# A change to a kernel

A Trainium2 kernel in raw Bass. Each change is traced through the code before it is run; then its result is given, and at the end why.

## The inputs

From the reference program:

~~~python
D_MODEL = 1024
BATCH = 1
SEQ = 512
DEPTH = 1
HG_HEADS = 8
HG_DK = 128
HG_DV = D_MODEL // HG_HEADS
HG_KW = HG_HEADS * HG_DK
HG_VW = HG_HEADS * HG_DV
CHUNK = 64
CV_WIDTH = D_MODEL
CV_GROUPS = 8
CONV_K = 3
PROJ_WIDTHS = (HG_KW, HG_KW, HG_VW, HG_VW, CV_WIDTH, CV_WIDTH, CV_WIDTH, D_MODEL, D_MODEL)
PROJ_W = sum(PROJ_WIDTHS)
SPLIT_IDX = tuple(int(v) for v in np.cumsum(PROJ_WIDTHS)[:-1])
N_KEYS = 128
N_EXPERTS = N_KEYS * N_KEYS
PK_HEADS = 8
PK_DKEY = 256
PK_HALF = PK_DKEY // 2
PK_TOPK = 16
PEER_BLOCK = 128
PLE_DIM = 256
LN_EPS = 1e-5
RMS_EPS = 1e-6
ALPHA = (2.0 * DEPTH) ** 0.25
BETA = (8.0 * DEPTH) ** -0.25
kernel_name = "hybrid_hgrn2_shortconv_peer_deepnorm"
_drawn_inputs = setup_inputs
def setup_inputs(seed: int = 0) -> dict:
    key = jax.random.key(seed)
    ks = jax.random.split(key, 20)
    f32 = jnp.float32
    nrm = lambda k, shape, s: jax.random.normal(k, shape, f32) * s
    return {
        "x": nrm(ks[0], (BATCH, SEQ, D_MODEL), 1.0),
        "p": nrm(ks[1], (DEPTH, BATCH, SEQ, PLE_DIM), 1.0),
        "w_in": nrm(ks[2], (DEPTH, D_MODEL, PROJ_W), D_MODEL ** -0.5),
        "lb_param": nrm(ks[3], (DEPTH + 1, HG_KW), 0.5),
        "hg_norm_g": 1.0 + nrm(ks[4], (DEPTH, HG_VW), 0.02),
        "conv_w": nrm(ks[5], (DEPTH, CONV_K, CV_WIDTH), CONV_K ** -0.5),
        "conv_b": nrm(ks[6], (DEPTH, CV_WIDTH), 0.02),
        "w_branch_a": nrm(ks[7], (DEPTH, HG_VW, D_MODEL), BETA * HG_VW ** -0.5),
        "w_branch_b": nrm(ks[8], (DEPTH, CV_WIDTH, D_MODEL), BETA * CV_WIDTH ** -0.5),
        "w_out": nrm(ks[9], (DEPTH, D_MODEL, D_MODEL), BETA * D_MODEL ** -0.5),
        "ln1_g": 1.0 + nrm(ks[10], (DEPTH, D_MODEL), 0.02),
        "ln1_b": nrm(ks[11], (DEPTH, D_MODEL), 0.02),
        "pk_w_q": nrm(ks[12], (DEPTH, D_MODEL, PK_HEADS * PK_DKEY), D_MODEL ** -0.5),
        "pk_sub_keys": nrm(ks[13], (DEPTH, PK_HEADS, 2, N_KEYS, PK_HALF), PK_HALF ** -0.5),
        "pk_u": nrm(ks[14], (DEPTH, N_EXPERTS, D_MODEL), D_MODEL ** -0.5),
        "pk_v": nrm(ks[15], (DEPTH, N_EXPERTS, D_MODEL), BETA),
        "ln2_g": 1.0 + nrm(ks[16], (DEPTH, D_MODEL), 0.02),
        "ln2_b": nrm(ks[17], (DEPTH, D_MODEL), 0.02),
        "ple_w_gate": nrm(ks[18], (DEPTH, D_MODEL, D_MODEL), D_MODEL ** -0.5),
        "ple_w_proj": nrm(ks[19], (DEPTH, PLE_DIM, D_MODEL), PLE_DIM ** -0.5),
    }
def setup_inputs(seed=0):
    import zlib
    import numpy as np
    out = dict(_drawn_inputs(seed))
    spreads = {}
    factors = {'hg_norm_g': 5.348, 'conv_b': 4.018, 'ln2_g': 3.176, 'ln2_b': 3.194}
    for name, (base, spread) in spreads.items():
        noise = np.random.default_rng([zlib.crc32(name.encode()), seed]).standard_normal(out[name].shape)
        drawn = base * np.exp(spread * noise) if base else spread * noise
        out[name] = __import__('jax').numpy.asarray(drawn.astype(out[name].dtype))
    for name, factor in factors.items():
        out[name] = (out[name] * factor).astype(out[name].dtype)
    return out
~~~

## The kernel

This version passes the check below. Parts that the changes do not touch are left out, as marked.

~~~python
from contextlib import ExitStack
import concourse.bass as bass
import numpy as np
from concourse import mybir
P = 128
F32 = mybir.dt.float32
F32R = mybir.dt.float32r
U32 = mybir.dt.uint32
ALU = mybir.AluOpType
ACT = mybir.ActivationFunctionType
AX_X = mybir.AxisListType.X
CW = 2 * P
def build(nc, x, x_t, p_t, w_in, vec_cols, w_branch_a, w_branch_b, w_out,
          ln1_g, ln1_b, pk_w_q, sub_keys_t, pk_uv, ln2_g, ln2_b, ple_w_gate, ple_w_proj, out):
    SEQ, D = x.shape[1], x.shape[2]
    TB = SEQ // P
    KT = D // P
# ... lines 18 to 20 left out
    PKH = sub_keys_t.shape[1] // 2
    NK = sub_keys_t.shape[2]
# ... lines 23 to 25 left out
    PLE = p_t.shape[2] * P
    UV, DR = 6, 4
    ITEMS = TB * PKH
    BLOCK_ROWS = TOPK * PKH
    ROWS = TOPK * ITEMS
    PIECES = [(0, 1), (1, TB)]
    xf = x.rearrange("a (b p) d -> p (a b) d", p=P)
    ctx = ExitStack()
    with ctx:
        K = 1024
        at = nc.sbuf_base + (-nc.sbuf_base) % 64
        def place(name, shape, dt, offset):
            return nc.alloc_sbuf_tensor_at(name, [P] + shape, dt, offset=offset)
# ... lines 39 to 43 left out
        o_w = o_ring + 48 * K
        o_conv = o_w + 16 * K
        o_misc = o_conv + 2 * (SEQ - P + 8) * 4
        x0_sb = place("x0_sb", [D], F32, o_x0)
        x1_sb = place("x1_sb", [TB - 1, D], F32, o_w)
        def x_of(b):
            return x0_sb[:] if b == 0 else x1_sb[:, b - 1, :]
        oT = place("oT", [KT, SEQ], F32, o_mix)
        ycT = place("ycT", [KT, SEQ], F32, o_mix + 16 * K)
        gaT = place("gaT", [KT, SEQ], F32, o_mix + 32 * K)
        gbT = place("gbT", [KT, SEQ], F32, o_mix + 48 * K)
        xTh = place("xTh", [KT, SEQ], F32R, o_xt)
# ... lines 56 to 61 stand in the diff
            return place(name, shape, dt, offset)
        e_pos = scratch("e_pos", [2, SEQ], o_mix + 32 * K)
        qe = scratch("qe", [2, SEQ], o_mix + 36 * K)
        ke = scratch("ke", [2, SEQ], o_mix + 40 * K)
        kend = scratch("kend", [2, SEQ], o_mix + 44 * K)
        og_silu = scratch("og_silu", [2, SEQ], o_mix + 48 * K)
        vT_sb = scratch("vT_sb", [SEQ], o_mix + 52 * K)
# ... lines 69 to 72 left out
        o_sq = scratch("o_sq", [SEQ], o_mix + 62 * K)
        z0 = o_ring
        sg_pos = scratch("sg_pos", [SEQ], z0)
        sg_neg = scratch("sg_neg", [SEQ], z0 + 2 * K)
        log_f = scratch("log_f", [SEQ], z0 + 4 * K)
        bcum = scratch("bcum", [SEQ], z0 + 6 * K)
        tail_e = scratch("tail_e", [SEQ], z0 + 8 * K)
        e_neg = scratch("e_neg", [SEQ], z0 + 10 * K)
        sg_og = scratch("sg_og", [SEQ], z0 + 12 * K)
        chunk_mask = scratch("chunk_mask", [SEQ], z0 + 14 * K)
        rms_ln = scratch("rms_ln", [SEQ], z0 + 16 * K)
        rms_r = scratch("rms_r", [SEQ], z0 + 18 * K)
# ... lines 85 to 92 left out
        ZQ = 4
# ... lines 94 to 115 left out
        keysT = place("keysT", [PKH * 2, NK], F32, o_raw + 3 * 8 * K)
# ... lines 117 to 119 left out
        ln2_gain, ln2_bias = place("ln2_gain", [D], F32, o_w + 12 * K), place("ln2_bias", [D], F32, o_x0)
# ... lines 121 to 127 left out
        x1T0 = ycT[:, :, 0:P]
        w_ple = place("w_ple", [PLE // P, D], F32, o_raw + 16 * K)
# ... lines 130 to 153 left out
        B = [psum[:, i, :] for i in range(8)]
        x_cur = psum[:, 2:4, :].rearrange("p a d -> p (a d)")
        def sem(name):
            return ctx.enter_context(nc.semaphore(name))
        x_in = [sem(f"x_in{b}") for b in range(TB)]
        zh_done, zl_done, zk_done = sem("zh_done"), sem("zl_done"), sem("zk_done")
# ... lines 160 to 166 stand in the diff
        xh_done, xl_done = sem("xh_done"), sem("xl_done")
        hi_done, lo_done, unit_done = sem("hi_done"), sem("lo_done"), sem("unit_done")
        f_sig, lnf_done, cum_done = sem("f_sig"), sem("lnf_done"), sem("cum_done")
        ep_done, en_done, dif_done, et_done = sem("ep_done"), sem("en_done"), sem("dif_done"), sem("et_done")
# ... lines 171 to 180 left out
        t_done = sem("t_done")
        t_dve, t_act = sem("t_dve"), sem("t_act")
        merged = sem("merged")
        keys_in = sem("keys_in")
# ... lines 185 to 195 left out
        gate_in, ple_in, ln2_in, p_in = sem("gate_in"), sem("ple_in"), sem("ln2_in"), sem("p_in")
# ... lines 197 to 203 left out
        def search_rows(i):
            if i == 1:
                return [k // 3 for k in range(STEPS)]
            if i == PKH:
                return [SCORE_ROW[0] + 2 + k // 2 for k in range(STEPS)]
            return [TOPK * (i - 2) + TOPK // 2 + k for k in range(STEPS)]
# ... lines 210 to 220 stand in the diff
        QUERY_ROW = [[Q0 + (n * 5 // 16 if h == 0 else 6 + n * 6 // 16 if h == 1 else 17 + 14 * (h - 2) + n * 9 // 16)
                      for n in range(2 * KT)] for h in range(PKH)]
        SCORE_ROW = [QUERY_ROW[h][-1] + 2 for h in range(PKH)]
        SEARCH = [(i, search_rows(i)) for i in range(1, ITEMS)]
        def shared(r):
            b, k = divmod(r, BLOCK_ROWS)
            if b == 0:
                if r <= OUT_ROW[-1]:
                    return True
                return r % 3 == 1 and r <= 120
            if b == 1:
# ... lines 232 to 238 stand in the diff
            return len([q for q in SHARED if q < BLOCK_ROWS * (b + 1)])
        def v_count(r):
            return r + 1 - len([q for q in SHARED if q <= r])
        def v_reader(r):
# ... lines 243 to 263 left out
        Q, FZ, IV, OG, CB, CC, CHH, GA, GB = range(9)
        A_SECT = [FZ, Q, IV, OG]
        A_UNITS = 4 * HEADS
        def unit_a(h, j):
            return 4 * h + j
        Z_PARTS = [(CHH, 0), (CC, 0), (CB, 0), (CHH, 1), (CC, 1), (CB, 1), (GA, 0), (GA, 1), (GB, 0), (GB, 1)]
        Z_BANK = [0, 1, 2, 0, 1, 2, 0, 1, 2, 0]
# ... lines 271 to 282 stand in the diff
            return raw_in[SLOT[name]], 16 * (names.index(name) + 1)
        def blocks(pc):
            return range(*PIECES[pc])
        USES, BANK = [], []
        def use(bk, *name):
            USES.append(name)
            BANK.append(bk)
        for m in range(len(Z_PARTS)):
            if m == 4:
                use(3, "ut", 0)
            if m == 5:
                use(6, "cbt", 0)
            if m == 7:
                use(7, "ut", 1)
            if m == 8:
                use(4, "cbt", 1)
            if m == 9:
                use(5, "branch0", 0)
            use(Z_BANK[m], "z", m)
        use(6, "branch0", 1)
        use(7, "branch0", 2)
        use(4, "branch0", 3)
        for kh in range(2):
# ... lines 306 to 320 stand in the diff
        USE = {name: n for n, name in enumerate(USES)}
        def by_vector_engine(u):
            if u[0] == "z":
                return Z_PARTS[u[1]][0] == CC
            if u[0] == "unit":
                return UNITS[u[1]][0] in (CC, CB)
            return u[0] in ("ut", "cbt", "branch0", "out0", "merge", "out")
        def bank(r):
            return BANK[r]
        def t_reader(r):
            vector = by_vector_engine(USES[r])
            n = len([u for u in USES[:r + 1] if by_vector_engine(u) == vector])
            return (t_dve if vector else t_act), n
        def z_read(n):
            m, kq = divmod(n, ZQ)
# ... lines 336 to 347 stand in the diff
                src = w_in[sect, pair] if isinstance(pair, int) else \
                    w_in[sect, bass.ds(pair, 1)].rearrange("a p k n -> p (a k) n")
                sp.dma_start(raw[:, slot], src).then_inc(raw_in[slot], 16)
            sp.dma_start(vecs[:], vec_cols).then_inc(vecs_in, 16)
            load(0, A_SECT[0], 0)
            for k in range(KT // 2):
                sp.dma_start(x_raw[:, 2 * k:2 * k + 2, :], x_t[:, 2 * k:2 * k + 2, :]).then_inc(xt_in[k], 16)
            for j in range(1, 4):
                load(j, A_SECT[j], 0)
            sp.dma_start(x0_sb[:], xf[:, 0, :]).then_inc(x_in[0], 16)
            with sp.Fori(1, HEADS // 2) as hp:
                for j in range(4):
# ... lines 360 to 366 stand in the diff
                        sp.wait_ge(lo_done, unit_a(HEADS - 1, 2 * m + i) + 1)
# ... lines 368 to 442 stand in the diff
            load_p(3)
            for i, (d0, d1) in enumerate(LAST_PARTS):
                sp.wait_ge(x3_done, TB + i)
                sp.dma_start(ov[:, TB - 1, d0:d1], x2[:, d0:d1]).then_inc(stored, 16)
            sp.wait_ge(stored, 16 * (TB + len(LAST_PARTS) - 1))
# ... lines 448 to 478 left out
        def _(act):
            def hi(n, s, kind_slot, half, loads):
                act.wait_ge(raw_in[kind_slot], 16 * loads)
# ... lines 482 to 545 left out
            def zh(n):
# ... lines 547 to 555 left out
                nc.scalar.activation(zw_hi[n % 4][:].rearrange("p k (a n) -> p a k n", a=2),
                                     raw[:, slots:slots + 2, 2 * kq:2 * kq + 2, :], ACT.Copy).then_inc(zh_done, 1)
            def z_out(m):
                sect, q = Z_PARTS[m]
                r = USE["z", m]
                act.wait_ge(t_done, r + 1)
# ... lines 562 to 564 left out
                elif sect == CHH:
                    if q > 0:
                        act.wait_ge(*t_reader(USE["z", 1]))
                    dst, f = ch_tok[:], ACT.Copy
                else:
                    if q > 0:
                        act.wait_ge(t_done, USE["cbt", 0] + 1)
                    dst, f = cb_tok[:], ACT.Copy
                nc.scalar.activation(dst, B[bank(r)][:], f).then_inc(t_act, 1)
# ... lines 574 to 614 left out
            def mix_out(kh):
                r = USE["mixt", kh]
                act.wait_ge(t_done, r + 1)
                nc.scalar.activation(mixT[:, 4 * kh:4 * kh + 4, :].rearrange("p k t -> p (k t)"), B[bank(r)][:],
                                     ACT.Copy).then_inc(t_act, 1)
            def unit_out(n):
                sect, c = UNITS[n]
                r = USE["unit", n]
                act.wait_ge(t_done, r + 1)
                src = B[bank(r)][:, 0:SEQ - P]
                if sect == CHH:
                    if c >= 2:
                        act.wait_ge(cv_step[c % 2], 3 * (c // 2))
                    nc.scalar.activation(u_pad[:, c % 2, 0:2], carry[:, c, :], ACT.Copy).then_inc(pad_done, 1)
                    nc.scalar.activation(u_pad[:, c % 2, 2:], src, ACT.Copy).then_inc(t_act, 1)
                else:
                    t = gaT if sect == GA else gbT
                    nc.scalar.activation(t[:, c, P:], src, ACT.Tanh, scale=0.5).then_inc(t_act, 1)
            def turn_out(pc, b):
                for kh in range(2):
                    r = USE["turn", pc, b, kh]
                    act.wait_ge(t_done, r + 1)
                    dst = x1T0[:, 4 * kh:4 * kh + 4, :] if b == 0 else oT[:, 4 * kh:4 * kh + 4, b * P:(b + 1) * P]
                    nc.scalar.activation(dst, B[bank(r)][:].rearrange("p (k t) -> p k t", t=P), ACT.Copy).then_inc(t_act, 1)
            def query_out(pc, h, parts=range(4)):
                bs = blocks(pc)
                n = P * len(bs)
                for i in parts:
                    r = USE["query", pc, h, i]
                    act.wait_ge(t_done, r + 1)
                    src = B[bank(r)][:, 0:n]
                    o = qhT[pc][:, i, 0:n] if i < 2 else scores[:, i - 2, h, bs[0] * P:bs[0] * P + n]
                    nc.scalar.activation(o, src, ACT.Copy).then_inc(t_act, 1)
# ... lines 648 to 650 left out
            def x_current(b):
                if b == 0:
                    act.wait_ge(x1_done, 1)
                    for bk in (2, 3):
                        act.wait_ge(*t_reader(last_in(bk)))
                else:
                    act.wait_ge(dot_done, BLOCK_ROWS * b)
                for i in range(2):
                    nc.scalar.activation(B[2 + i][:], x_of(b)[:, i * 512:(i + 1) * 512], ACT.Copy).then_inc(x1_cur, 1)
# ... lines 660 to 663 left out
            def row(r):
# ... lines 665 to 676 left out
                if n >= DR:
                    act.wait_ge(v_used, n - DR + 1)
                nc.scalar.activation(diag[:, n % DR, :], ident[:], ACT.Copy,
# ... lines 680 to 693 stand in the diff
                        root_of(b, ln_var, ln_root, True)
                    if r == TURN_ROW[b] + 1:
                        turn_out(1, b)
                for h in range(PKH):
                    for a in range(2):
                        if r == QUERY_ROW[h][KT * a + KT - 1] + 1:
                            query_out(1, h, [a])
                    if r == SCORE_ROW[h] + 1:
                        query_out(1, h, [2, 3])
            def x2_turn_out(b):
                for kh in range(2):
                    act.wait_ge(x2_tr, 2 * b + kh + 1)
                    nc.scalar.activation(x2T[:, 4 * kh:4 * kh + 4, :].rearrange("p k t -> p (k t)"), B[6 + kh][:],
                                         ACT.Copy).then_inc(x2T_done, 1)
            def gate_tanh(b, i):
                act.wait_ge(g_mm, 2 * b + i + 1)
                nc.scalar.activation(gate[:, i * 512:(i + 1) * 512], B[6 + i][:], ACT.Tanh, scale=0.5).then_inc(g_sig, 1)
# ... lines 711 to 716 stand in the diff
            exps_of(0)
            x_current(0)
            query_out(0, 2)
            query_out(0, 3)
# ... lines 721 to 743 left out
        def _(dve):
# ... lines 745 to 823 left out
            def zl(n):
# ... lines 825 to 829 left out
                V.tensor_tensor(tiles(zw_lo[n % 4][:]), raw[:, slots:slots + 2, 2 * kq:2 * kq + 2, :],
                                tiles(zw_hi[n % 4][:].bitcast(F32)), ALU.subtract).then_inc(zl_done, 1)
# ... lines 832 to 843 left out
            def u_of(q):
                r = USE["z", 3 * q + 1]
                dve.wait_ge(t_done, r + 1)
                dve.wait_ge(*t_reader(USE["z", 3 * q]))
                if q > 0:
                    dve.wait_ge(t_done, USE["ut", 0] + 1)
                V.tensor_tensor(u_tok[:], B[bank(r)][:], ch_tok[:], ALU.mult).then_inc(t_dve, 1)
            def conv0(q):
                r = USE["ut", q]
                dve.wait_ge(t_done, r + 1)
# ... lines 854 to 870 left out
            def gate_conv0(q):
                r = USE["cbt", q]
                dve.wait_ge(t_done, r + 1)
                dve.wait_ge(*t_reader(USE["ut", q]))
                y = ycT[:, 4 * q:4 * q + 4, 0:P]
                V.tensor_tensor(y, y, B[bank(r)][:].rearrange("p (k t) -> p k t", t=P), ALU.mult).then_inc(t_dve, 1)
            def mix0(n):
                ab, q = divmod(n, 2)
                r = USE["branch0", n]
                d = slice(q * HW, (q + 1) * HW)
                dve.wait_ge(t_done, r + 1)
                dve.wait_ge(*t_reader(USE["z", 6 + n]))
                if ab == 0:
                    V.tensor_tensor(mix_tok[:, d], ga_tok[:, d], B[bank(r)][:], ALU.mult).then_inc(t_dve, 1)
                else:
                    V.tensor_tensor(gb_tok[:, d], gb_tok[:, d], B[bank(r)][:], ALU.mult).then_inc(t_dve, 1)
                    dve.wait_ge(*t_reader(r))
                    V.tensor_tensor(mix_tok[:, d], mix_tok[:, d], gb_tok[:, d], ALU.add).then_inc(mix_step, 1)
            def residual0(q):
                r = USE["out0", q]
                d = slice(q * HW, (q + 1) * HW)
                dve.wait_ge(x_in[0], 16)
                dve.wait_ge(t_done, r + 1)
# ... lines 894 to 924 left out
                zl(n)
            def conv_in(n):
                c = UNITS[n][1]
# ... lines 928 to 934 stand in the diff
            def conv_tap(n, j):
                c = UNITS[n][1]
                u, step = u_pad[:, c % 2], cv_step[c % 2]
                dve.wait_ge(step, 3 * (c // 2) + 2 - j)
                dve.wait_ge(pad_done, c + 1)
                V.scalar_tensor_tensor(out=ycT[:, c, P:], in0=u[:, j:j + SEQ - P], scalar=conv_w(j, c), in1=ycT[:, c, P:],
                                       op0=ALU.mult, op1=ALU.add).then_inc(step, 1)
            def conv_out(n):
                c = UNITS[n][1]
                r = USE["unit", n]
                dve.wait_ge(t_done, r + 1)
                dve.wait_ge(cv_step[c % 2], 3 * (c // 2) + 3)
                V.tensor_tensor(ycT[:, c, P:], ycT[:, c, P:], B[bank(r)][:, 0:SEQ - P], ALU.mult).then_inc(t_dve, 1)
            def merge(pc, c, i):
                bs = blocks(pc)
                t = slice(bs[0] * P, (bs[-1] + 1) * P)
                n = P * len(bs)
                r = USE["merge", pc, c, i]
                g = (gaT, gbT)[i // 2][:, 2 * c + i % 2, t]
                dve.wait_ge(t_done, r + 1)
                if i == 0 and c == 0:
                    dve.wait_ge(*t_reader(USE["unit", len(UNITS) - 1]))
                V.scalar_tensor_tensor(out=g, in0=g, scalar=1.0, in1=B[bank(r)][:, 0:n],
                                       op0=ALU.add, op1=ALU.mult).then_inc(t_dve, 1)
                if i >= 2:
                    k = 2 * c + i - 2
                    dve.wait_ge(*t_reader(r))
                    V.tensor_tensor(gaT[:, k, t], gaT[:, k, t], gbT[:, k, t], ALU.add).then_inc(merged, 1)
            def residual(pc, c, b):
                r = USE["out", pc, c, b]
                if c == 0:
                    dve.wait_ge(x_in[b], 16)
                dve.wait_ge(t_done, r + 1)
# ... lines 968 to 970 left out
            def norm_stats(src, step, ready=None):
                for i in range(2):
                    if ready:
                        dve.wait_ge(ready[0], ready[1] + i)
                    V.bn_stats(stats[:, i, :], src[:, i * 512:(i + 1) * 512]).then_inc(step, 1)
# ... lines 976 to 991 left out
            def norm1_stats(b):
                dve.wait_ge(*t_reader(USE["out0", 1] if b == 0 else USE["out", 1, 3, b]))
# ... lines 994 to 1008 left out
            def search(i, k):
# ... lines 1010 to 1013 left out
                if k == 0:
                    dve.wait_ge(*t_reader(USE["query", min(i // PKH, 1), i % PKH, 3]))
# ... lines 1016 to 1110 left out
            def fin_scale(b):
                if b == 0:
                    dve.wait_ge(ln2_in, 16)
                norm_scale(b, x2[:], x2[:], ln2[0], x2_step, x2_var)
            def fin_shift(b):
                if b == 0:
                    dve.wait_ge(ln2_in, 32)
# ... lines 1118 to 1206 left out
        def _(pe):
            T = nc.tensor
            pe.wait_ge(consts, CONSTS)
            def unit(n, s, bk):
# ... lines 1211 to 1218 left out
            def turn(g, s):
# ... lines 1220 to 1258 left out
            def mean_square(g):
                pe.wait_ge(sq_done, g + 1)
                T.matmul(B[4][:], ones[:], o_sq[:], start=True, stop=True).then_inc(rms_done, 1)
# ... lines 1262 to 1288 left out
            def t_free(r):
                before = [q for q in range(r) if bank(q) == bank(r)]
                pe.wait_ge(*(t_reader(before[-1]) if before else AFTER_HEADS[bank(r)]))
            def z_tile(m):
                r = USE["z", m]
                t_free(r)
                for kq in range(ZQ):
                    n = ZQ * m + kq
                    pe.wait_ge(zl_done, n + 1)
                    for k2 in range(KT // ZQ):
                        k = KT // ZQ * kq + k2
                        for i, (xx, w) in enumerate(((xTh, zw_hi), (xTh, zw_lo), (xTl, zw_hi))):
                            last = T.matmul(B[bank(r)][:], xx[:, k, 0:P], w[n % 4][:, k2, :], start=(k == 0 and i == 0),
                                            stop=(k == KT - 1 and i == 2))
                    last.then_inc(t_done if kq == ZQ - 1 else zk_done, 1)
            def turn_tok(src, ready, *name):
# ... lines 1305 to 1307 left out
                for i in range(4):
                    last = T.transpose(B[bank(r)][:, i * P:(i + 1) * P], src[:, i * P:(i + 1) * P], ident[:])
                last.then_inc(t_done, 1)
            def pair0(r, name, lhs):
                t_free(r)
# ... lines 1313 to 1319 stand in the diff
                if n == 0:
                    pe.wait_ge(oT_done, HEADS)
                if n == 2:
                    pe.wait_ge(*t_reader(USE["cbt", 1]))
                pair0(USE["branch0", n], ("branch0", n), (oT, ycT)[n // 2])
            def mix_turn(kh):
                if kh == 0:
                    pe.wait_ge(mix_step, 1)
                turn_tok(mix_tok[:, kh * HW:(kh + 1) * HW], (mix_step, kh + 1), "mixt", kh)
            def out0(q):
                if q == 0:
                    pe.wait_ge(*t_reader(USE["mixt", 1]))
                pair0(USE["out0", q], ("out0", q), mixT)
            def unit_mm(n, k):
                r = USE["unit", n]
                if k == 0:
                    if n == 0:
                        pe.wait_ge(xT_in, 16)
# ... lines 1338 to 1344 stand in the diff
            def merge(pc, c, i, ks=range(KT)):
                bs = blocks(pc)
# ... lines 1347 to 1353 stand in the diff
                        pe.wait_ge(*loaded("merge", 2 * c + ab))
# ... lines 1355 to 1373 stand in the diff
            def turn_x(pc, b):
                pe.wait_ge(x1_done, b + 1)
                for kh in range(2):
                    r = USE["turn", pc, b, kh]
                    t_free(r)
                    for k in range(4):
                        last = T.transpose(B[bank(r)][:, k * P:(k + 1) * P],
                                           x_of(b)[:, (4 * kh + k) * P:(4 * kh + k + 1) * P], ident[:])
                    last.then_inc(t_done, 1)
            def query(pc, h, a, ks=range(KT)):
# ... lines 1384 to 1391 stand in the diff
                        pe.wait_ge(*loaded("query", pc, h))
# ... lines 1393 to 1399 stand in the diff
            def score(pc, h):
                bs = blocks(pc)
                if pc == 0 and h == 0:
                    pe.wait_ge(keys_in, 16)
                for a in range(2):
                    r = USE["query", pc, h, 2 + a]
                    t_free(r)
                    pe.wait_ge(*t_reader(USE["query", pc, h, a]))
                    for i in range(len(bs)):
                        last = T.matmul(B[bank(r)][:, i * P:(i + 1) * P], qhT[pc][:, a, i * P:(i + 1) * P],
                                        keysT[:, 2 * h + a, :], start=True, stop=True, skip_group_check=True)
                    last.then_inc(t_done, 1)
            FIRST = [min(r for r in range(BLOCK_ROWS * b, BLOCK_ROWS * (b + 1)) if r not in SHARED) for b in range(TB)]
            def sum_v(r):
# ... lines 1414 to 1416 left out
                if r in FIRST and b == 0:
                    for bk in range(2):
                        pe.wait_ge(*t_reader(last_in(bk)))
# ... lines 1420 to 1422 left out
                for i in range(2):
                    last = T.matmul(B[i][:], diag[:, n % DR, :], uv[:, r % UV, D + i * 512:D + (i + 1) * 512],
# ... lines 1425 to 1433 left out
            def x2_turn(b):
                for kh in range(2):
                    pe.wait_ge(x2_done, b + 1 + (kh if b == TB - 1 else 0))
                    if b == 0:
                        pe.wait_ge(*t_reader(last_in(6 + kh)))
                    else:
                        pe.wait_ge(fin_step, 2 * b)
                    for k in range(4):
                        last = T.transpose(B[6 + kh][:, k * P:(k + 1) * P],
                                           x2[:, (4 * kh + k) * P:(4 * kh + k + 1) * P], ident[:])
                    last.then_inc(x2_tr, 1)
            def gate_mm(b, n):
# ... lines 1446 to 1450 left out
                last = T.matmul(B[6 + i][:], x2T[:, k, :], w_gate[:, k, i * 512:(i + 1) * 512],
# ... lines 1452 to 1454 left out
            def proj_mm(b, n):
                i, k = divmod(n, PLE // P)
                if n == 0:
                    pe.wait_ge(p_in, 16 * b + 16)
                    if b == 0:
                        pe.wait_ge(ple_in, 16)
                if k == 0 and b < TB - 1:
                    pe.wait_ge(g_sig, 2 * b + i + 1)
                if k == 0 and b == TB - 1:
                    pe.wait_ge(*t_reader(last_in(4 + i)))
                last = T.matmul(B[P_BANK[b == TB - 1] + i][:], pT[:, k, :], w_ple[:, k, i * 512:(i + 1) * 512],
                                start=(k == 0), stop=(k == PLE // P - 1), skip_group_check=True)
                if k == PLE // P - 1:
                    last.then_inc(p_mm, 1)
# ... lines 1469 to 1480 stand in the diff
                            unit_mm(n, i)
                for n, t in enumerate(MERGE_ROW):
                    if r == t:
                        merge(1, n // (4 * KT), n // KT % 4, [n % KT])
                for n, t in enumerate(OUT_ROW):
# ... lines 1486 to 1491 left out
                for h in range(PKH):
                    for n, t in enumerate(QUERY_ROW[h]):
                        if r == t:
                            query(1, h, n // KT, [n % KT])
                    if r == SCORE_ROW[h]:
                        score(1, h)
            z_tile(0)
            turn(HEADS - 1, 1)
# ... lines 1500 to 1505 left out
            turn_tok(u_tok, t_reader(USE["z", 1]), "ut", 0)
            z_tile(4)
            turn_tok(cb_tok, t_reader(USE["z", 2]), "cbt", 0)
            z_tile(5)
            z_tile(6)
            turn_tok(u_tok, t_reader(USE["z", 4]), "ut", 1)
            z_tile(7)
            turn_tok(cb_tok, t_reader(USE["z", 5]), "cbt", 1)
            z_tile(8)
            branch0(0)
            z_tile(9)
            for n in range(1, 4):
# ... lines 1518 to 1525 stand in the diff
                query(0, h, 1)
                score(0, h)
            for r in range(ROWS):
# ... lines 1529 to 1550 left out
            for i, (d0, d1) in enumerate(LAST_PARTS):
                for k in range(KT):
                    if i == 0 and k % 4 == 0:
                        pe.wait_ge(x2T_done, 2 * (TB - 1) + k // 4 + 1)
                    last = T.matmul(B[LAST_BANK[i]][:, 0:d1 - d0], x2T[:, k, :], w_gate[:, k, d0:d1],
# ... lines 1556 to 1564 left out
def kernel(**inputs):
# ... lines 1566 to 1570 left out
    w_in = _chunks(given["w_in"][0])
# ... lines 1572 to 1601 left out
~~~

## The check

Each version is built for the chip and then run in the instruction-level simulator with its race detector on. The run must end, and the outputs must be finite and agree with the reference within bounds. A version can fail by a data race, a semaphore race, a deadlock, NaN or inf, wrong values, a read of memory that it has not written, or a refusal by the build. The simulator fills memory that was never written with NaN and refuses most reads of bytes that still belong to an earlier tile.

## Change 1, to the kernel above

~~~diff
--- before.py
+++ after.py
@@ -56,6 +56,9 @@
         xTl = place("xTl", [KT, SEQ], F32R, o_xt + 16 * K)
         xT = place("xT", [KT, SEQ], F32, o_xt + 16 * K)
         raw = place("raw", [4, KT, CW], F32, o_raw)
+        raw_w = place("raw_w", [2, KT, CW], F32, o_w)
+        def slot(i):
+            return raw[:, i] if i < 4 else raw_w[:, i - 4]
         w_hi = place("w_hi", [2, KT, P], F32R, o_w)
         w_lo = place("w_lo", [2, KT, P], F32R, o_w + 8 * K)
         def scratch(name, shape, offset, dt=F32):
@@ -160,7 +163,7 @@
         xT_in = sem("xT_in")
         yc0_step, yc0_done, mix_step = sem("yc0_step"), sem("yc0_done"), sem("mix_step")
         vecs_in = sem("vecs_in")
-        raw_in = [sem(f"raw_in{i}") for i in range(4)]
+        raw_in = [sem(f"raw_in{i}") for i in range(6)]
         consts = sem("consts")
         lb_step = sem("lb_step")
         xt_in = [sem(f"xt_in{k}") for k in range(KT // 2)]
@@ -210,11 +213,14 @@
         UNITS = [(sect, 2 * cp + i) for cp in range(KT // 2) for sect in (6, 5, 4) for i in range(2)]
         UNITS += [(sect, 2 * cp + i) for sect in (7, 8) for cp in range(KT // 2) for i in range(2)]
         UNIT_MM = KT
-        QUERY0_ROW = {h: 2 * (h - 4) for h in range(4, PKH)}
-        UNIT_ROW = [[9 + (UNIT_MM * n + i) * 52 // (UNIT_MM * len(UNITS)) for i in range(UNIT_MM)] for n in range(len(UNITS))]
+        QUERY0_ROW = {h: 4 * (h - 4) for h in range(4, PKH)}
+        EARLY = 2
+        UNIT_ROW = [[-1] * UNIT_MM] * EARLY
+        UNIT_ROW += [[(UNIT_MM * n + i) * 58 // (UNIT_MM * (len(UNITS) - EARLY)) for i in range(UNIT_MM)]
+                     for n in range(len(UNITS) - EARLY)]
         UNIT_END = [rows[-1] for rows in UNIT_ROW]
-        MERGE_ROW = [61 + n * 20 // 128 for n in range(16 * KT)]
-        OUT_ROW = [83 + n * 11 // 96 for n in range(4 * (TB - 1) * KT)]
+        MERGE_ROW = [58 + n * 20 // 128 for n in range(16 * KT)]
+        OUT_ROW = [80 + n * 11 // 96 for n in range(4 * (TB - 1) * KT)]
         NORM_ROW = [None] + [OUT_ROW[-1] + 1 + 2 * b for b in range(1, TB)]
         TURN_ROW = [None] + [NORM_ROW[b] + 3 for b in range(1, TB)]
         Q0 = TURN_ROW[-1] + 2
@@ -232,7 +238,7 @@
                 return k % 2 == 0 if 4 <= k <= 30 else 30 < k <= 104 and k % 3 == 1
             return k % 4 == 0 and 4 <= k <= 30
         SHARED = [r for r in range(ROWS) if shared(r)]
-        SHARED_LAG = 2
+        SHARED_LAG = 1
         JOBS_FIRST = OUT_ROW[-1]
         ACC_ROW = [BLOCK_ROWS * b + t for b, t in enumerate((BLOCK_ROWS - 2, 118, 44, 44))]
         def shared_to(b):
@@ -271,12 +277,14 @@
         LOADS = [(("a", hp, j), j) for hp in range(HEADS // 2) for j in range(4)]
         LOADS += [(("z", m, i), 2 * (m % 2) + i) for m in range(len(Z_PARTS)) for i in range(2)]
         LOADS += [(("branch0", n, i), 2 * (n % 2) + i) for n in range(4) for i in range(2)]
-        LOADS += [(("out0", n, i), 2 * n + i) for n in range(2) for i in range(2)]
-        LOADS += [(("query", 0, h), h % 3) for h in range(PKH)]
-        LOADS += [(("unit", n), (n + 2) % 3) for n in range(len(UNITS) // 2)]
-        LOADS += [(("merge", m), (m + 1) % 2) for m in range(8)]
-        LOADS += [(("out", c), (c + 1) % 2) for c in range(4)]
-        LOADS += [(("query", 1, h), (h + 1) % 2) for h in range(PKH)]
+        LOADS += [(("out0", 0, i), 4 + i) for i in range(2)]
+        LOADS += [(("unit", n), n) for n in range(2)]
+        LOADS += [(("out0", 1, i), 2 + i) for i in range(2)]
+        LOADS += [(("query", 0, h), (4, 5, 2)[h % 3]) for h in range(PKH)]
+        LOADS += [(("unit", n), n - 2 if n < 4 else (n - 2) % 3) for n in range(2, len(UNITS) // 2)]
+        LOADS += [(("merge", m), m % 3) for m in range(8)]
+        LOADS += [(("out", c), (c + 2) % 3) for c in range(4)]
+        LOADS += [(("query", 1, h), h % 2) for h in range(PKH)]
         SLOT = dict(LOADS)
         def loaded(*name):
             names = [n for n, slot in LOADS if slot == SLOT[name]]
@@ -306,15 +314,27 @@
             use(5 + kh, "mixt", kh)
         use(7, "out0", 0)
         use(4, "out0", 1)
+        UNIT_BANK = (0, 1, 4, 5)
+        for n in range(EARLY):
+            use(UNIT_BANK[n % 4], "unit", n)
         for kh in range(2):
-            use(5 + kh, "turn", 0, 0, kh)
-        rest = [("query", 0, h, i) for h in range(PKH) for i in range(4)]
-        rest += [("unit", n) for n in range(len(UNITS))]
-        rest += [("merge", 1, c, i) for c in range(4) for i in range(4)]
+            use(6 + kh, "turn", 0, 0, kh)
+        for h in range(4):
+            for i in range(4):
+                use(6 + i % 2, "query", 0, h, i)
+        for r in range(UNIT_END[-1] + 1):
+            for h in range(4, PKH):
+                for i in range(4):
+                    if r == QUERY0_ROW[h] + 2 * (i // 2):
+                        use(6 + i % 2, "query", 0, h, i)
+            for n in range(len(UNITS)):
+                if r == UNIT_END[n]:
+                    use(UNIT_BANK[n % 4], "unit", n)
+        rest = [("merge", 1, c, i) for c in range(4) for i in range(4)]
         rest += [("out", 1, c, b) for c in range(4) for b in blocks(1)]
         rest += [("turn", 1, b, kh) for b in blocks(1) for kh in range(2)]
         for n, name in enumerate(rest):
-            use(4 + (n + 3) % 4, *name)
+            use(4 + (n + 2) % 4, *name)
         for h in range(PKH):
             for i in range(4):
                 use(4 + i % 2, "query", 1, h, i)
@@ -336,12 +356,10 @@
             return (t_done, USE["z", m] + 1) if kq == ZQ - 1 else (zk_done, (ZQ - 1) * m + kq + 1)
         def last_in(bk):
             return max(r for r in range(len(USES)) if bank(r) == bk)
-        def chunk_end(pc, m):
+        def chunk_end(m):
             if m < 8:
                 return USE["merge", 1, m // 2, 2 * (m % 2) + 1] + 1
-            if m < 12:
-                return USE["out", 1, m - 8, TB - 1] + 1
-            return USE["query", 1, m - 12, 1] + 1
+            return USE["out", 1, m - 8, TB - 1] + 1
         @block.sync
         def _(sp):
             def load(slot, sect, pair):
@@ -360,7 +378,7 @@
                     wait_apart(sp, lo_done, 8 * hp - 8 + 5 + j)
                     load(j, A_SECT[j], hp)
             def fetch(src, *name):
-                sp.dma_start(raw[:, SLOT[name]], src).then_inc(raw_in[SLOT[name]], 16)
+                sp.dma_start(slot(SLOT[name]), src).then_inc(raw_in[SLOT[name]], 16)
             for m, (sect, q) in enumerate(Z_PARTS):
                 for i in range(2):
                     if m < 2:
@@ -368,75 +386,102 @@
                     else:
                         sp.wait_ge(zl_done, ZQ * (m - 1))
                     fetch(w_in[sect, 2 * q + i], "z", m, i)
-            for n in range(4):
-                if n < 2:
-                    sp.wait_ge(zl_done, ZQ * (len(Z_PARTS) - 1 + n))
-                else:
-                    sp.wait_ge(t_done, USE["branch0", n - 2] + 1)
+            def fetch_pair(src, *name):
                 for i in range(2):
-                    fetch((w_branch_a, w_branch_b)[n // 2][2 * (n % 2) + i], "branch0", n, i)
+                    fetch(src[i], *name, i)
+            for n in range(2):
+                sp.wait_ge(zl_done, ZQ * (len(Z_PARTS) - 1 + n))
+                fetch_pair(w_branch_a[2 * n:2 * n + 2], "branch0", n)
+            sp.wait_ge(t_done, USE["branch0", 0] + 1)
+            fetch_pair(w_branch_b[0:2], "branch0", 2)
+            sp.wait_ge(t_done, USE["z", len(Z_PARTS) - 1] + 1)
+            sp.dma_start(xT[:, :, P:], x_t[:, :, P:]).then_inc(xT_in, 16)
+            fetch_pair(w_out[0:2], "out0", 0)
+            sp.wait_ge(t_done, USE["branch0", 1] + 1)
+            fetch_pair(w_branch_b[2:4], "branch0", 3)
+            def unit_fetch(n):
+                sect, c = UNITS[2 * n]
+                fetch(w_in[sect, c // 2], "unit", n)
+            sp.wait_ge(t_done, USE["branch0", 2] + 1)
+            unit_fetch(0)
+            unit_fetch(1)
             sp.wait_ge(oT_done, HEADS)
             for i, g in enumerate((ln1_g, ln1_b)):
                 sp.dma_start(ln1[i], g[0].partition_broadcast(P).rearrange("p (k t) -> p k t", t=P)).then_inc(ln1_in, 16)
-            sp.wait_ge(t_done, USE["z", len(Z_PARTS) - 1] + 1)
-            sp.dma_start(xT[:, :, P:], x_t[:, :, P:]).then_inc(xT_in, 16)
-            for n in range(2):
-                sp.wait_ge(t_done, USE["branch0", n + 2] + 1)
-                for i in range(2):
-                    fetch(w_out[2 * n + i], "out0", n, i)
-            for h in range(PKH):
-                if h < 3:
-                    sp.wait_ge(t_done, USE["out0", h // 2] + 1)
+            sp.wait_ge(t_done, USE["branch0", 3] + 1)
+            fetch_pair(w_out[2:4], "out0", 1)
+            sp.wait_ge(t_done, USE["out0", 0] + 1)
+            fetch(pk_w_q[0], "query", 0, 0)
+            fetch(pk_w_q[1], "query", 0, 1)
+            sp.wait_ge(t_done, USE["out0", 1] + 1)
+            sp.dma_start(keysT[:], sub_keys_t).then_inc(keys_in, 16)
+            fetch(pk_w_q[2], "query", 0, 2)
+            sp.wait_ge(t_done, USE["unit", 1] + 1)
+            unit_fetch(2)
+            for h in (3, 4, 5):
+                sp.wait_ge(t_done, USE["query", 0, h - 3, 1] + 1)
+                fetch(pk_w_q[h], "query", 0, h)
+            sp.wait_ge(t_done, USE["unit", 3] + 1)
+            unit_fetch(3)
+            for h in (6, 7):
+                sp.wait_ge(t_done, USE["query", 0, h - 3, 1] + 1)
+                fetch(pk_w_q[h], "query", 0, h)
+            def first_parts(n):
+                if n < TB:
+                    sp.dma_start(x_of(n), xf[:, n, :]).then_inc(x_in[n], 16)
                 else:
-                    sp.wait_ge(t_done, USE["query", 0, h - 3, 1] + 1)
-                fetch(pk_w_q[h], "query", 0, h)
-                if h == 2:
-                    sp.dma_start(keysT[:], sub_keys_t).then_inc(keys_in, 16)
-            for n in range(len(UNITS) // 2):
-                if n < 3:
-                    sp.wait_ge(t_done, USE["query", 0, PKH - 3 + n, 1] + 1)
+                    sp.dma_start(ln2_gain[:], ln2_g[0].partition_broadcast(P)).then_inc(ln2_in, 16)
+            for n in range(4, len(UNITS) // 2):
+                if n == 4:
+                    sp.wait_ge(t_done, USE["query", 0, 5, 1] + 1)
+                elif n < 7:
+                    sp.wait_ge(t_done, USE["unit", 2 * (n - 3) + 1] + 1)
                 else:
                     sp.wait_ge(t_done, USE["unit", 2 * (n - 3) + 1] + 1)
-                sect, c = UNITS[2 * n]
-                fetch(w_in[sect, c // 2], "unit", n)
+                unit_fetch(n)
+                if n == 8:
+                    sp.wait_ge(t_done, USE["query", 0, PKH - 1, 1] + 1)
+                if 8 <= n < 8 + TB:
+                    first_parts(n - 7)
             def tail_fetch(m, src, *name):
-                if m < 2:
-                    sp.wait_ge(t_done, USE["unit", len(UNITS) - 5 + 4 * m] + 1)
+                if m < 3:
+                    sp.wait_ge(t_done, USE["unit", len(UNITS) - 5 + 2 * m] + 1)
                 else:
-                    sp.wait_ge(t_done, chunk_end(1, m - 2))
+                    sp.wait_ge(t_done, chunk_end(m - 3))
                 fetch(src, *name)
-            tail_fetch(0, w_branch_a[0], "merge", 0)
-            tail_fetch(1, w_branch_b[0], "merge", 1)
-            sp.wait_ge(t_done, USE["unit", len(UNITS) - 1] + 1)
-            sp.dma_start(w_ple[:], ple_w_proj).then_inc(ple_in, 16)
-            for b in range(1, TB):
-                sp.dma_start(x_of(b), xf[:, b, :]).then_inc(x_in[b], 16)
-            sp.dma_start(ln2_gain[:], ln2_g[0].partition_broadcast(P)).then_inc(ln2_in, 16)
-            for m in range(2, 8):
+            for m in range(8):
                 tail_fetch(m, (w_branch_a, w_branch_b)[m % 2][m // 2], "merge", m)
             for c in range(4):
                 tail_fetch(8 + c, w_out[c], "out", c)
+            def query_fetch(h):
+                if h < 2:
+                    sp.wait_ge(t_done, chunk_end(9 + h))
+                else:
+                    sp.wait_ge(t_done, USE["query", 1, h - 2, 1] + 1)
+                fetch(pk_w_q[h], "query", 1, h)
             ov = out.rearrange("a (b p) d -> p (a b) d", p=P)
             def store(b):
                 sp.wait_ge(x3_done, b + 1)
                 sp.dma_start(ov[:, b, :], x2[:]).then_inc(stored, 16)
             def load_p(b):
                 sp.dma_start(pT[:], p_t[b]).then_inc(p_in, 16)
-            tail_fetch(12, pk_w_q[0], "query", 1, 0)
-            tail_fetch(13, pk_w_q[1], "query", 1, 1)
+            query_fetch(0)
+            query_fetch(1)
+            sp.wait_ge(t_done, chunk_end(11))
+            sp.dma_start(w_ple[:], ple_w_proj).then_inc(ple_in, 16)
             sp.wait_ge(x1_done, TB)
             sp.dma_start(w_gate[:], ple_w_gate).then_inc(gate_in, 16)
-            tail_fetch(14, pk_w_q[2], "query", 1, 2)
-            tail_fetch(15, pk_w_q[3], "query", 1, 3)
+            query_fetch(2)
+            query_fetch(3)
             load_p(0)
             sp.wait_ge(acc_out, 2)
             sp.dma_start(ln2_bias[:], ln2_b[0].partition_broadcast(P)).then_inc(ln2_in, 16)
-            tail_fetch(16, pk_w_q[4], "query", 1, 4)
-            tail_fetch(17, pk_w_q[5], "query", 1, 5)
-            tail_fetch(18, pk_w_q[6], "query", 1, 6)
+            query_fetch(4)
+            query_fetch(5)
+            query_fetch(6)
             store(0)
             load_p(1)
-            tail_fetch(19, pk_w_q[7], "query", 1, 7)
+            query_fetch(7)
             store(1)
             load_p(2)
             store(2)
@@ -680,14 +725,12 @@
                                      scale=coef[:, r % 8:r % 8 + 1]).then_inc(diag_done, 1)
             def tail_row(r):
                 for h in range(4, PKH):
+                    if r == QUERY0_ROW[h] + 1:
+                        query_out(0, h, [0, 1])
                     if r == QUERY0_ROW[h] + 3:
                         query_out(0, h, [2, 3])
-                    if h + 1 < PKH and r == QUERY0_ROW[h + 1] + 1:
-                        query_out(0, h + 1, [0, 1])
-                    if h == 4 and r == QUERY0_ROW[h] + 1:
-                        query_out(0, h, [0, 1])
                 for n in range(len(UNITS)):
-                    if r == UNIT_END[n] + 1 and not by_vector_engine(("unit", n)):
+                    if n >= EARLY and r == UNIT_END[n] + 1 and not by_vector_engine(("unit", n)):
                         unit_out(n)
                 for b in range(1, TB):
                     if r == NORM_ROW[b] + 1:
@@ -711,6 +754,8 @@
             for kh in range(2):
                 mix_out(kh)
             root_of(0, ln_var, ln_root)
+            for n in range(EARLY):
+                unit_out(n)
             turn_out(0, 0)
             query_out(0, 0)
             query_out(0, 1)
@@ -928,7 +973,7 @@
                 r = USE["unit", n]
                 u, step = u_pad[:, c % 2], cv_step[c % 2]
                 dve.wait_ge(t_done, r + 1)
-                dve.wait_ge(*t_reader(r - 2))
+                dve.wait_ge(*t_reader(USE["unit", n - 2]))
                 V.tensor_tensor(u[:, 2:], u[:, 2:], B[bank(r)][:, 0:SEQ - P], ALU.mult).then_inc(t_dve, 1)
                 dve.wait_ge(*t_reader(r))
                 V.tensor_scalar(ycT[:, c, P:], u[:, 2:], conv_w(2, c), conv_w(3, c), ALU.mult, ALU.add).then_inc(step, 1)
@@ -1313,7 +1358,7 @@
                 for i in range(2):
                     pe.wait_ge(*loaded(*name, i))
                     for k in range(KT):
-                        last = T.matmul(B[bank(r)][:, i * CW:(i + 1) * CW], lhs[:, k, 0:P], raw[:, SLOT[name + (i,)], k, :],
+                        last = T.matmul(B[bank(r)][:, i * CW:(i + 1) * CW], lhs[:, k, 0:P], slot(SLOT[name + (i,)])[:, k, :],
                                         start=(k == 0 and i == 0), stop=(k == KT - 1), skip_group_check=True)
                 last.then_inc(t_done, 1)
             def branch0(n):
@@ -1338,7 +1383,7 @@
                     pe.wait_ge(*loaded("unit", n // 2))
                     t_free(r)
                 half = n % 2
-                last = T.matmul(B[bank(r)][:, 0:SEQ - P], raw[:, SLOT["unit", n // 2], k, half * P:half * P + P],
+                last = T.matmul(B[bank(r)][:, 0:SEQ - P], slot(SLOT["unit", n // 2])[:, k, half * P:half * P + P],
                                 xT[:, k, P:], start=(k == 0), stop=(k == KT - 1), skip_group_check=True)
                 if k == KT - 1:
                     last.then_inc(t_done, 1)
@@ -1347,7 +1392,7 @@
                 t = slice(bs[0] * P, (bs[-1] + 1) * P)
                 n = P * len(bs)
                 ab, half = i // 2, i % 2
-                slot = SLOT["merge", 2 * c + ab]
+                w = slot(SLOT["merge", 2 * c + ab])
                 r = USE["merge", pc, c, i]
                 for k in ks:
                     if k == 0:
@@ -1355,19 +1400,19 @@
                         if c == 0 and i == 2:
                             pe.wait_ge(*t_reader(USE["unit", UNITS.index((CB, KT - 1))]))
                         t_free(r)
-                    last = T.matmul(B[bank(r)][:, 0:n], raw[:, slot, k, half * P:half * P + P],
+                    last = T.matmul(B[bank(r)][:, 0:n], w[:, k, half * P:half * P + P],
                                     (oT, ycT)[ab][:, k, t], start=(k == 0), stop=(k == KT - 1), skip_group_check=True)
                     if k == KT - 1:
                         last.then_inc(t_done, 1)
             def out_chunk(pc, c, b, ks=range(KT)):
-                slot = SLOT["out", c]
+                w = slot(SLOT["out", c])
                 r = USE["out", pc, c, b]
                 for k in ks:
                     if k == 0:
                         pe.wait_ge(*loaded("out", c))
                         pe.wait_ge(merged, KT)
                         t_free(r)
-                    last = T.matmul(B[bank(r)][:, 0:CW], gaT[:, k, b * P:(b + 1) * P], raw[:, slot, k, :],
+                    last = T.matmul(B[bank(r)][:, 0:CW], gaT[:, k, b * P:(b + 1) * P], w[:, k, :],
                                     start=(k == 0), stop=(k == KT - 1), skip_group_check=True)
                     if k == KT - 1:
                         last.then_inc(t_done, 1)
@@ -1384,8 +1429,8 @@
                 bs = blocks(pc)
                 t = slice(bs[0] * P, (bs[-1] + 1) * P)
                 n = P * len(bs)
-                slot = SLOT["query", pc, h]
-                xT = x1T0 if pc == 0 else oT[:, :, P:]
+                w = slot(SLOT["query", pc, h])
+                turned = x1T0 if pc == 0 else oT[:, :, P:]
                 r = USE["query", pc, h, a]
                 for k in ks:
                     if k == 0:
@@ -1393,7 +1438,7 @@
                         if h == 0:
                             pe.wait_ge(*t_reader(USE["turn", pc, bs[-1], 1]))
                         t_free(r)
-                    last = T.matmul(B[bank(r)][:, 0:n], raw[:, slot, k, a * P:a * P + P], xT[:, k, :],
+                    last = T.matmul(B[bank(r)][:, 0:n], w[:, k, a * P:a * P + P], turned[:, k, :],
                                     start=(k == 0), stop=(k == KT - 1), skip_group_check=True)
                     if k == KT - 1:
                         last.then_inc(t_done, 1)
@@ -1469,12 +1514,10 @@
             def tail_row(r):
                 for h in range(4, PKH):
                     if r == QUERY0_ROW[h]:
-                        if h > 4:
-                            score(0, h - 1)
                         query(0, h, 0)
                         query(0, h, 1)
-                if r == QUERY0_ROW[PKH - 1] + 2:
-                    score(0, PKH - 1)
+                    if r == QUERY0_ROW[h] + 2:
+                        score(0, h)
                 for n in range(len(UNITS)):
                     for i in range(UNIT_MM):
                         if r == UNIT_ROW[n][i]:
@@ -1518,8 +1561,13 @@
                 branch0(n)
             for kh in range(2):
                 mix_turn(kh)
+            for i in range(7):
+                unit_mm(0, i)
             for q in range(2):
                 out0(q)
+            unit_mm(0, 7)
+            for i in range(UNIT_MM):
+                unit_mm(1, i)
             turn_x(0, 0)
             for h in range(4):
                 query(0, h, 0)
~~~

### Trace

1. The diff in order.
 - `raw_w` [2, KT, CW] F32 (16 KiB) at `o_w`, with helper `slot(i)`.
 - `raw_in` goes from 4 to 6 semaphores.
 - Row tables: `QUERY0_ROW` 0, 4, 8, 12; `EARLY = 2`; unit, merge and out rows move.
 - `SHARED_LAG` 2 to 1.
 - `LOADS`: new slots for out0, query, unit, merge and out.
 - `USES`: unit banks (0, 1, 4, 5), query banks 6 and 7, rotation changed for `rest`.
 - `chunk_end` loses `pc` and the query case.
 - Sync stream: order and waits of nearly every fetch, of `xT`, `x1_sb`, `ln2_gain` and `w_ple`.
 - Scalar stream: query and early unit readouts. Vector stream: one wait in `conv_in`.
 - Tensor stream: `slot(...)` operands, `turned`, score rows, units 0 and 1 around `out0`.

2. Sizes. `raw_w` is 2·8·256·4 = 16384 bytes per partition, from `o_w` to `o_conv = o_w + 16 * K`. It aliases `w_hi` and `w_lo` (8 KiB each), later `x1_sb` (12 KiB) and `ln2_gain` (4 KiB at `o_w + 12 * K`). No space is added.

3. Row tables. There are 24 + 16 = 40 units. The 38 late ones end at row 303*58//304 = 57, and merges start at 58. Merges reach 58 + 19 = 77; out runs 80 to 90. The early -1 rows match no row of `range(ROWS)`, so those units are not issued twice.

4. Does the `USES` order equal the tensor engine's `t_done` order? The code issues units 0 (k 0..6), out0 0, out0 1, unit 0 (k 7), unit 1, turn. Unit 0 increments only at k = KT - 1, hence after both out0, as `USES` has it. In rows, query parts 0 and 1 come at Q and parts 2 and 3 at Q + 2, before the units of that row; the build loop has the same nesting. At row 2, score(4) precedes unit 3, whose end is 15*58//304 = 2. The orders agree.

5. Does the scalar engine's `t_act` order match? After `mix_out`, it runs `unit_out` 0 and 1 (sect 6, CHH, not vector), then `turn_out`, then queries 0 to 3. In rows it reads queries at Q + 1 and Q + 3 before units at end + 1, the `USES` order shifted by one row. `n >= EARLY` blocks a second read of unit 0. The count holds.

6. Interleaved accumulation: unit 0 is open in bank 0 while out0 uses banks 7 and 4. The Trainium skill's PSUM page confines a start's clear to the output's bank, so the partial sum of unit 0 survives. `t_free` before unit 0 waits for the reader of z 9 (bank 0), and before unit 1 for z 7 (bank 1).

7. Do units in banks 0 and 1 collide with `sum_v`? `shared(r)` is true for r up to 90, so the first sum of block 0 comes after row 90. `FIRST` then waits `t_reader(last_in(bk))`, now units 36 and 37. That wait closes it on the printed users.

8. Slots 0 to 3, first trips. Branch0 0 waits zl 36, branch0 1 zl 40; branch0 2 waits for branch0 0, branch0 3 for branch0 1. Unit fetches 0 and 1 (slots 0, 1) wait for branch0 2. Out0 1 (slots 2, 3) waits for branch0 3. Then `keysT` (slot 3) and query 2 (slot 2) wait for out0 1.

9. Unit fetches, middle and last. Fetch 2 (slot 0) waits unit 1; fetch 3 (slot 1) waits unit 3; fetch 4 (slot 2) waits query 5. Fetch 5 waits unit 5, whose pair was fetch 2; fetch 6 waits unit 7; fetch 7 waits unit 9. Fetches 17, 18 and 19 sit in slots 0, 1, 2. Merges 0, 1, 2 wait units 35, 37, 39: exact.

10. Tail. Merge 3 (slot 0) waits `chunk_end(0)`, the end of merge 0's two products. Out 0 (slot 2) follows merge 5; out 3 (slot 2) follows out 0. Query 0 (slot 0) waits `chunk_end(9)`, out 1; query 1 (slot 1) waits out 2. `w_ple` (slot 2) waits out 3 through `chunk_end(11)`, and is read after `ple_in`.

11. Slots 4 and 5. Out0 0 is issued after `t_done` of z 9. Are readers of `w_hi` and `w_lo` finished? The tensor engine's readers precede z 9 on its queue, and that engine's matmuls complete in program order. Queries 0, 3, 6 use slot 4 and 1, 4, 7 slot 5; query 0 waits out0 0, query 3 waits query 0, and so on. The addresses of `zw_hi`, `mixT` and the `_tok` buffers are left out.

12. `xT` and out0 0 now precede the sync wait `oT_done`. Is a head-phase access lost? `branch0(0)` waits `oT_done, HEADS` and precedes `z_tile(9)`; z 9 done therefore implies it.

13. `x1_sb` early: the first load sits at n == 8, after `t_done` of query 0,7,1, so every query read of slots 4 and 5 is complete. n = 8, 9, 10 load blocks 1, 2, 3; n = 11 gives `first_parts(4)`, `ln2_gain`. `residual` waits `x_in[b]`, `fin_scale` waits `ln2_in`.

14. Counts in `raw_in`: slot 4 order is out0, query 0, 3, 6 in both `LOADS` and the stream. Slot 2 is branch0 1, branch0 3, out0 1, query 2, query 5, unit 4, unit 7. Slot 0 is branch0 2, unit 0, unit 2, unit 5. Each reload follows a reader that waited for the preceding load, so no two loads share a semaphore in flight.

15. Can the sync queue block itself? It waits for unit 3 (row 2) before fetching query 6 (row 8) and query 7 (row 12). Units 2 and 3 use fetch 1, already issued. Fetch 3 is needed by unit 6, at 32*58//304 = row 6. Fetch 4 waits query 5 (row 4) and feeds unit 8 at row 9. At n == 8 it waits unit 11 (row 15), then query 7 (row 12). No cycle is found.

16. Engine cycles: score at Q + 2 needs the scalar readout at Q + 1; query 5 at row 4 needs the readout of row 3. `conv_in` used `r - 2`, no longer the matching unit now that queries interleave; `USE["unit", n - 2]` is CHH of the same column.

17. `u_pad` is filled earlier. `unit_out(0)` reads `carry[:, 0]`; unit 0 follows `branch0(2)`, which waits the vector readout of cbt 1, later than both `conv0` calls. The carry writer and `u_pad`'s address are unprinted. `qhT` is rewritten after `t_done` of the next query, which follows the previous score.

18. `SHARED_LAG` has its uses unprinted; nothing printed shows a cycle. The name `slot` is shadowed by comprehension variables and the parameter of `load`; `turned` avoids hiding `xT`.

19. Weighing: no printed access loses its order. The riskiest new access is the out0 0 load into `o_w`, closed by `sp.wait_ge(t_done, USE["z", len(Z_PARTS) - 1] + 1)`. The residue is unprinted aliasing of `o_w` and the lag. The forecast is a pass.

Verdict before the run: it passes the check (chance of passing: 74 in 100).

### Result

The version passed the check. It also gave the right result on a Trainium2 chip.

## Why change 1 passed

A near version deadlocked:

~~~text
DeadlockException: Deadlock detected!
simulate(): machine quiescent with 28 timeline(s) still parked — deadlock:
  core 0 I-11624: parked on SemWait { wait: SyncWait { sync_type: semaphore, id: 163, ant_name: Some("t_act"), wait_mode: sem_ge_imm, wait_value: Some(14), wait_reg: None }, receive_overhead_ns: 12 }
  core 0 I-281: parked on SemWait { wait: SyncWait { sync_type: semaphore, id: 161, ant_name: Some("t_done"), wait_mode: sem_ge_imm, wait_value: Some(28), wait_reg: None }, receive_overhead_ns: 0 }
[cut]
~~~

From that version to this one:

~~~diff
--- before.py
+++ after.py
@@ -731,5 +731,5 @@
                         query_out(0, h, [2, 3])
                 for n in range(len(UNITS)):
-                    if r == UNIT_END[n] + 1 and not by_vector_engine(("unit", n)):
+                    if n >= EARLY and r == UNIT_END[n] + 1 and not by_vector_engine(("unit", n)):
                         unit_out(n)
                 for b in range(1, TB):
@@ -755,4 +755,6 @@
                 mix_out(kh)
             root_of(0, ln_var, ln_root)
+            for n in range(EARLY):
+                unit_out(n)
             turn_out(0, 0)
             query_out(0, 0)
~~~

For the products in `USES`, nearly every wait on PSUM reuse counts `t_act` or `t_dve` in `USES` order, so the scalar engine must read its banks in that order. The place most easily broken is units 0 and 1: `USES` puts them before the first turn, and their `UNIT_END` is -1. The printed lines that keep it right are `for n in range(EARLY): unit_out(n)` ahead of `turn_out(0, 0)`, with `n >= EARLY` stopping a second readout in row 0.

The count: eight z parts and two mixt give `t_act` 10, the units 11 and 12, the turn 13 and 14. `query(0, 0, 0)` waits for `t_reader(USE["turn", pc, bs[-1], 1])`, which is `t_act` 14.

The near version read both units in `tail_row(0)`, where -1 + 1 = 0, behind `query_out(0, 0)`. After the turn `t_act` stood at 12. The tensor engine waited for 14, and `query_out` for a query product (`t_done` 27) that could not start. The message's `t_act` wait of 14 fits that tensor wait. Its `t_done` wait of 28 is query 0, head 0, part 1, likely the sync queue's wait before fetching query 3. The message names no engine, and the rest is cut. The deciding rule comes from the code: `t_reader` counts by place in `USES`.

The trace in hindsight. The forecast was right. Step 5 decided it: the early readouts put the scalar order back in step with `USES`, and `n >= EARLY` prevents a repeat. It did not work out the value at stake, 14, which the near run shows. Steps 11, 17 and 18 left open the unprinted `zw_hi`, `mixT`, `_tok` and `u_pad` addresses, the `carry` writer and the uses of `SHARED_LAG`. The simulator pass shows that none of these fails there, and the separate chip run gave the right result.

To carry over. Where a wait counts readouts by their place in one list, as `t_reader` does over `USES`, moving a product earlier in that list requires moving its readout on the reading engine to the same place; compare the two orders entry by entry, start-up entries included.
